# A change to a kernel

A Trainium2 kernel in raw Bass. Each change is traced through the code before it is run; then its result is given, and at the end why.

## The inputs

From the reference program:

~~~python
D_MODEL = 1024
BATCH = 1
SEQ = 2048
DEPTH = 1
DEC_BATCH = 8
DEC_SEQ = 1
PAST_LEN = 16384
PAGE_SIZE = 128
D_MIX = D_MODEL
W_A = D_MIX // 2
H_A = 4
DH_A = W_A // H_A
W_B = D_MIX - W_A
G_B = 4
DG_B = W_B // G_B
CHUNK_B = 128
MLSTM_CHUNK = 128
CONV_W = 4
QK_W = 2 * W_A
D_IN = QK_W + 2 * W_A + 2 * H_A + 2 * W_B
SPLIT_POINTS = (QK_W, QK_W + W_A, QK_W + 2 * W_A, QK_W + 2 * W_A + H_A, QK_W + 2 * W_A + 2 * H_A, QK_W + 2 * W_A + 2 * H_A + W_B)
N_GROUPS = 4
EXPERTS_PER_GROUP = 8
N_EXPERTS = N_GROUPS * EXPERTS_PER_GROUP
TOP_K_IN_GROUP = 2
D_FF_EXPERT = D_MODEL // 2
MOE_BLOCK = 128
PLE_DIM = 256
EPS = 1e-6
kernel_name = 'hymba_mlstm_chunkmlp_hmoe_step'
_drawn_inputs = setup_inputs
def setup_inputs(seed: int = 0) -> dict:
    key = jax.random.key(seed)
    ks = iter(jax.random.split(key, 48))
    def nrm(shape, scale):
        return scale * jax.random.normal(next(ks), shape, jnp.float32)
    def gain(shape):
        return 1.0 + nrm(shape, 0.05)
    f_bias = jnp.linspace(3.0, 6.0, H_A, dtype=jnp.float32)[None, :] + nrm((DEPTH, H_A), 0.1)
    return {
        'x_prompt': nrm((BATCH, SEQ, D_MODEL), 1.0),
        'x_sample': nrm((DEC_BATCH, DEC_SEQ, D_MODEL), 1.0),
        'state_C': nrm((DEPTH, DEC_BATCH, H_A, DH_A, DH_A), 0.3),
        'state_n': nrm((DEPTH, DEC_BATCH, H_A, DH_A), 0.3),
        'state_m': jax.random.uniform(next(ks), (DEPTH, DEC_BATCH, H_A), jnp.float32, -1.0, 2.0),
        'state_conv': nrm((DEPTH, DEC_BATCH, CONV_W - 1, QK_W), 1.0),
        'p_prompt': nrm((DEPTH, BATCH, SEQ, PLE_DIM), 1.0),
        'p_sample': nrm((DEPTH, DEC_BATCH, DEC_SEQ, PLE_DIM), 1.0),
        'norm_mix_g': gain((DEPTH, D_MODEL)),
        'w_in': nrm((DEPTH, D_MODEL, D_IN), D_MODEL ** -0.5),
        'conv_w': nrm((DEPTH, CONV_W, QK_W), CONV_W ** -0.5),
        'conv_b': nrm((DEPTH, QK_W), 0.02),
        'b_igate': nrm((DEPTH, H_A), 0.1),
        'b_fgate': f_bias,
        'hnorm_g': gain((DEPTH, W_A)),
        'vnorm_g': gain((DEPTH, W_B)),
        'w_s': nrm((DEPTH, G_B, CHUNK_B, CHUNK_B), CHUNK_B ** -0.5),
        'b_s': 1.0 + nrm((DEPTH, G_B, CHUNK_B), 0.1),
        'w_out': nrm((DEPTH, D_MIX, D_MODEL), D_MIX ** -0.5),
        'norm_ffn_g': gain((DEPTH, D_MODEL)),
        'router_g_w': nrm((DEPTH, D_MODEL, N_GROUPS), D_MODEL ** -0.5),
        'router_g_b': nrm((DEPTH, N_GROUPS), 0.01),
        'router_e_w': nrm((DEPTH, D_MODEL, N_EXPERTS), D_MODEL ** -0.5),
        'router_e_b': nrm((DEPTH, N_EXPERTS), 0.01),
        'w1': nrm((DEPTH, N_EXPERTS, D_MODEL, D_FF_EXPERT), D_MODEL ** -0.5),
        'w3': nrm((DEPTH, N_EXPERTS, D_MODEL, D_FF_EXPERT), D_MODEL ** -0.5),
        'w2': nrm((DEPTH, N_EXPERTS, D_FF_EXPERT, D_MODEL), D_FF_EXPERT ** -0.5),
        'w_ple': nrm((DEPTH, PLE_DIM, D_MODEL), PLE_DIM ** -0.5),
        'ple_norm_g': gain((DEPTH, D_MODEL)),
        'w_ple_gate': nrm((DEPTH, D_MODEL, D_MODEL), D_MODEL ** -0.5),
        'final_norm_g': gain((D_MODEL,)),
    }
def setup_inputs(seed=0):
    import zlib
    import numpy as np
    out = dict(_drawn_inputs(seed))
    spreads = {}
    factors = {'router_g_b': 8.0, 'router_e_b': 4.867}
    for name, (base, spread) in spreads.items():
        noise = np.random.default_rng([zlib.crc32(name.encode()), seed]).standard_normal(out[name].shape)
        drawn = base * np.exp(spread * noise) if base else spread * noise
        out[name] = __import__('jax').numpy.asarray(drawn.astype(out[name].dtype))
    for name, factor in factors.items():
        out[name] = (out[name] * factor).astype(out[name].dtype)
    return out
~~~

## The kernel

This version passes the check below. Parts that the changes do not touch are left out, as marked.

~~~python
from contextlib import ExitStack
import concourse.bass as bass
from concourse import mybir
F32 = mybir.dt.float32
F32R = mybir.dt.float32r
I32 = mybir.dt.int32
ALU = mybir.AluOpType
ACT = mybir.ActivationFunctionType
AX = mybir.AxisListType.X
P = 128
D = 1024
KD = D // P
SEQ = 2048
NT = SEQ // P
NS = 8
# ... lines 16 to 57 left out
def program(nc, a, o):
    with ExitStack() as whole:
# ... lines 60 to 98 left out
        with ExitStack() as body:
            w_hi += [body.enter_context(nc.sbuf_tensor(f"w_hi{s}", [P, PART], F32R)) for s in range(2, SLOTS)]
            w_lo += [body.enter_context(nc.sbuf_tensor(f"w_lo{s}", [P, PART], F32R)) for s in range(2, SLOTS)]
            with ExitStack() as mix_scope:
# ... lines 103 to 913 left out
                with ExitStack() as two_scope:
# ... lines 915 to 967 left out
                    (route_steps, gv_steps, rstd_h_steps, tok_steps, rank_steps, wst_ready, xr_loaded, ha_loaded,
                     h_stored, hn_stored, v_out, u_in, vb_in, gelu_sq, gelu_w, gelu_in, gelu_tanh, gelu_ready, gv_sq, gv_rstd,
                     vn_ready, z_mm, z_used, mix_ready, mix_tp, mixT_hi_ready, mixT_lo_ready, y_mm, h_ready, h_sq, h_rstd, hn_ready, hn_tp,
                     hnT_ready, log_mm, g_neg, e_diff, e_exp, oh_ready, pos_mm, idx_ready, scattered, prep2_tp, prep2_in, o_hi, o_lo) = [
                         sem(n) for n in (
                             "route_steps gv_steps rstd_h_steps tok_steps rank_steps wst_ready xr_loaded ha_loaded "
                             "h_stored hn_stored v_out u_in vb_in gelu_sq gelu_w gelu_in gelu_tanh gelu_ready gv_sq gv_rstd "
                             "vn_ready z_mm z_used mix_ready mix_tp mixT_hi_ready mixT_lo_ready y_mm h_ready h_sq h_rstd hn_ready hn_tp "
# ... lines 976 to 980 left out
                    def tiles(step, behind={}, within={}):
                        def loop(eng):
                            def run(u, r, r_next, r_last):
                                if u in within:
                                    step(u, r, r_next, r_last, within[u])
                                else:
                                    step(u, r, r_next, r_last)
# ... lines 988 to 1006 left out
                    with nc.Block() as block:
                        @block.sync
                        def _(sp_):
# ... lines 1010 to 1014 left out
                            def keep_hn(u, r):
                                sp_.wait_ge(hn_ready, u + 1)
                                sp_.dma_start(hn_dram[bass.ds(u * P, r), :], hn[0:r, :]).then_inc(hn_stored, 16)
                            def step(u, r, r_next, r_last):
                                if past(u, 0):
                                    keep_hn(u - 1, r_last)
                                if r_next == P:
                                    sp_.wait_ge(vb_mm, u + 2)
                                    load_split_x(sp_, u + 2)
                                if r_next:
                                    sp_.wait_ge(mix_tp, u + 1)
                                    if r_next == NS:
                                        sp_.wait_ge(d_ha_kept, 16)
                                    load_ha(u + 1, r_next)
                                sp_.wait_ge(h_ready, u + 1)
                                if r_next:
                                    load_rows(u + 1, r_next)
# ... lines 1032 to 1083 left out
                                sp_.dma_start(d_o8, s_dram[3]).then_inc(d_tokens, 16)
                                sp_.dma_start(d_g8, a["hnorm_g"][0, :].partition_broadcast(NS)).then_inc(d_tokens, 16)
                            def keep_samples():
                                sp_.wait_ge(d_ha, 1)
                                sp_.dma_start(ha_dram[NT * P:NT * P + NS, :], d_h8).then_inc(d_ha_kept, 16)
                            load_samples()
                            tiles(step, {2: keep_state, 3: keep_m, 4: lambda: keep_c(1), 5: lambda: keep_c(2), 6: lambda: keep_c(3), 7: lambda: keep_c(4),
                                         8: lambda: keep_c(5), 9: lambda: keep_c(6), 10: keep_row, 11: load_heads, 13: keep_samples})(sp_)
                            sp_.wait_ge(d_out, 32)
                            sp_.wait_ge(vn_ready, NTILE)
                            sp_.dma_start(o["v_s"][0].rearrange("b s (h c) -> (b s) h c", h=H), vn[0:NS, :, :]).then_inc(v_out, 16)
                            keep_hn(NT, NS)
                            sp_.wait_ge(h_stored, 16 * NTILE)
                            sp_.wait_ge(hn_stored, 16 * NTILE)
                            sp_.wait_ge(v_out, 16)
                        @block.tensor
                        def _(pe):
                            def project_u(u):
                                pe.wait_ge(x2_loaded, 32 * u + 32)
                                if past(u, 0):
                                    pe.wait_ge(u_in, u)
                                project(pe, A, 0).then_inc(u_mm, 1)
                            def project_vb(u, between=None):
                                if past(u, 0):
                                    pe.wait_ge(vb_in, u)
                                project(pe, B, 1, between=between).then_inc(vb_mm, 1)
                            def chunk_mlp(u):
                                pe.wait_ge(vn_ready, u + 1)
                                if past(u, 1):
                                    pe.wait_ge(idx_ready, u - 1)
                                for g in range(H):
                                    ins = pe.matmul(heads(SS)[:, g, :], wst[:, g, :], vn[:, g, :], start=True, stop=True)
                                ins.then_inc(z_mm, 1)
                            def hn_transposes(u, r, mixed=0):
                                pe.wait_ge(hn_ready, u + 1)
                                pe.wait_ge(mixT_lo_ready, 2 * (u + mixed) + 2)
                                transposes(pe, hn, r).then_inc(hn_tp, 1)
                            def mix_transposes(u, r):
                                pe.wait_ge(mix_ready, u + 1)
                                pe.wait_ge(ha_loaded, 16 * u + 16)
                                if isinstance(u, int) and u == NT:
                                    pe.wait_ge(mixT_lo_ready, 2 * u)
                                elif past(u, 0):
                                    pe.wait_ge(hnT_ready, 2 * u)
                                transposes(pe, mix, r).then_inc(mix_tp, 1)
                            def logits(u, r):
                                pe.wait_ge(hnT_ready, 2 * u + 2)
                                if past(u, 0):
                                    pe.wait_ge(g_neg, u)
                                for k in range(KD):
                                    ins = pe.matmul(LOG[0:r, :], hnT[:, k, 0:r], rw[:, k, :], start=(k == 0), stop=(k == KD - 1))
                                ins.then_inc(log_mm, 1)
                            def out_projection(u, between=None):
                                if past(u, 0):
                                    pe.wait_ge(h_ready, u)
                                for n in range(2):
                                    wh, wl = (b[2 + n][:, :].rearrange("p (k n) -> p k n", k=KD) for b in (w_hi, w_lo))
                                    for k in range(KD):
                                        if not past(u, 0) and k % 2 == 0:
                                            pe.wait_ge(o_lo, n * PIECES + k // 2 + 1)
                                        if n == 0 and k % 4 == 0:
                                            pe.wait_ge(mixT_hi_ready, 2 * u + k // 4 + 1)
                                        pe.matmul(Q[n][:, :], mixT_hi[:, k, :], wh[:, k, :], start=(k == 0), stop=False)
                                        pe.matmul(Q[n][:, :], mixT_hi[:, k, :], wl[:, k, :], start=False, stop=False)
                                    if n == 0:
                                        pe.wait_ge(mixT_lo_ready, 2 * u + 2)
                                    for k in range(KD):
                                        ins = pe.matmul(Q[n][:, :], mixT_lo[:, k, :], wh[:, k, :], start=False, stop=(k == KD - 1))
                                    ins.then_inc(y_mm, 1)
                                    if n == 0 and between:
                                        between()
                            def positions(u, r, z_seen):
                                pe.wait_ge(oh_ready, u + 1)
                                pe.wait_ge(z_used, z_seen)
                                pe.matmul(POS[0:r, :], tri[0:r, 0:r], taken[0:r, :], start=True, stop=False)
                                pe.matmul(POS[0:r, :], ones[:, 0:r], seen[:, :], start=False, stop=True).then_inc(pos_mm, 1)
# ... lines 1160 to 1167 stand in the diff
                                if not past(u, 0):
                                    project_vb(u + 1)
                                    pe.wait_ge(wst_ready, 1)
                                chunk_mlp(u)
                                if past(u, 0):
                                    project_vb(u + 1, lambda: hn_transposes(u - 1, r_last))
                                mix_transposes(u, r)
                                if past(u, 0):
                                    logits(u - 1, r_last)
                                out_projection(u)
                                if past(u, 0):
                                    positions(u - 1, r_last, u + 1)
                            pe.wait_ge(prep2_loaded, 32)
                            for g in range(H):
                                pe.transpose(heads(SS)[:, g, :], wsraw[:, g, :], ident[:, :])
                            pe.transpose(PS[7][:, 0:H], bsr, ident[0:H, 0:H]).then_inc(prep2_tp, 1)
                            pe.wait_ge(small_loaded, 16 * 8)
                            tiles(step)(pe)
                            hn_transposes(NT, NS)
                            logits(NT, NS)
                            pe.wait_ge(idx_ready, NT)
                            positions(NT, NS, NT)
                            pe.wait_ge(idx_ready, NTILE)
                            pe.matmul(POS, ones[:, :], seen[:, :], start=True, stop=True).then_inc(pos_mm, 1)
                        @block.scalar
                        def _(act):
                            def copy(out, in_):
                                return act.activation(out, in_, ACT.Copy)
                            def take_u(u, r, bank=A):
                                act.wait_ge(u_mm, u + 1)
                                if past(u, 0):
                                    act.wait_ge(gelu_ready, u)
                                copy(uv[0:r, 0, :], bank[0:r, :]).then_inc(u_in, 1)
                            def take_vb(u, r, bank=B):
                                act.wait_ge(vb_mm, u + 1)
                                copy(uv[0:r, 1, :], bank[0:r, :]).then_inc(vb_in, 1)
                            def mix_halves(u, r):
                                act.wait_ge(mix_tp, u + 1)
                                if past(u, 0):
                                    act.wait_ge(y_mm, 2 * u)
                                for half in range(2):
                                    copy(mixT_hi[:, 4 * half:4 * half + 4, 0:r], heads(T[half])[:, :, 0:r]).then_inc(mixT_hi_ready, 1)
                            def hn_halves(u, r):
                                act.wait_ge(hn_tp, u + 1)
                                if past(u, 0):
                                    act.wait_ge(log_mm, u)
                                for half in range(2):
                                    copy(hnT[:, 4 * half:4 * half + 4, 0:r], heads(T[half])[:, :, 0:r]).then_inc(hnT_ready, 1)
                            def gelu_t(u, r):
                                act.wait_ge(gelu_in, u + 1)
                                act.activation(gt[0:r, :, :], ge[0:r, :, :], ACT.Tanh, scale=GELU_C).then_inc(gelu_tanh, 1)
                            def v_squares(u, r):
                                act.wait_ge(gelu_ready, u + 1)
                                for h in range(H):
                                    ins = act.activation(junk[0:r, h * P:(h + 1) * P], ge[0:r, 1, h * P:(h + 1) * P], ACT.Square,
                                                         accum_out=stat[0:r, 16 + h:17 + h])
                                ins.then_inc(gv_sq, 1)
                            def square_h(u, r):
                                act.wait_ge(h_ready, u + 1)
                                act.activation(junk[0:r, :], h_sb[0:r, :], ACT.Square, accum_out=stat[0:r, 8:9]).then_inc(h_sq, 1)
                            def routing_exps(u, r):
                                act.wait_ge(g_neg, u + 1)
                                act.activation(rs[0:r, 4:8], lg[0:r, 0:NG], ACT.Exp, bias=rs[0:r, 0:1], accum_out=rs[0:r, 1:2])
                                act.wait_ge(e_diff, u + 1)
                                act.activation(rs[0:r, 9:10], rs[0:r, 8:9], ACT.Exp).then_inc(e_exp, 1)
                            def step(u, r, r_next, r_last):
                                if r_next:
                                    take_u(u + 1, r_next)
                                    if past(u, 0):
                                        hn_halves(u - 1, r_last)
                                    else:
                                        out_hi(act, 5)
                                        out_hi(act, 6)
# ... lines 1241 to 1255 stand in the diff
                            copy(wsraw[:, :, :], heads(SS)).then_inc(prep2_in, 1)
                            copy(bst[:, :], PS[7][:, 0:H]).then_inc(prep2_in, 1)
                            out_hi(act, 0)
                            gelu_t(0, P)
                            out_hi(act, 1)
                            out_hi(act, 2)
                            v_squares(0, P)
                            out_hi(act, 3)
                            out_hi(act, 4)
                            def sample_gates():
                                act.wait_ge(d_gate, 1)
                                act.activation(G(8), G(7), ACT.Exp, scale=-1.0).then_inc(d_act, 1)
                                act.wait_ge(d_act, 1)
                                act.activation(G(8), G(8), ACT.Ln, bias=1.0).then_inc(d_act, 1)
                            def sample_exps():
                                act.wait_ge(d_mt, 1)
                                act.activation(G(11, 3), G(11, 3), ACT.Exp).then_inc(d_act, 1)
                            def sample_squares():
                                act.wait_ge(d_tokens, 48)
                                for h in range(H):
                                    act.activation((d_q, d_k, d_prod, d_kw)[h][0:NS, :], d_h8[:, h * P:(h + 1) * P], ACT.Square, accum_out=G(20 + h)[0:NS])
                                act.activation(d_o8, d_o8, ACT.Tanh, scale=0.5).then_inc(d_act, 1)
                            tiles(step, {0: sample_gates, 1: sample_exps, 12: sample_squares})(act)
                            hn_halves(NT, NS)
                            routing_exps(NT, NS)
                        @block.vector
                        def _(dve):
                            TT, TS, STT = dve.tensor_tensor, dve.tensor_scalar, dve.scalar_tensor_tensor
                            def norm_h(u, r):
                                dve.wait_ge(h_rstd, u + 1)
                                if past(u, 0):
                                    dve.wait_ge(hn_stored, 16 * u)
                                    dve.wait_ge(hn_tp, u)
                                STT(hn[0:r, :], h_sb[0:r, :], stat[0:r, 9:10], gffn_b[0:r, :], ALU.mult, ALU.mult).then_inc(hn_ready, 1)
                            def mlp_out(u, r):
                                if past(u, 0):
                                    dve.wait_ge(mix_tp, u)
                                if r == P:
                                    dve.wait_ge(z_mm, u + 1)
                                    TT(zz[:, :, :], heads(SS), bst[:, :].unsqueeze(2).to_broadcast([P, H, P]), ALU.add).then_inc(z_used, 1)
                                    dve.wait_ge(z_used, u + 1)
                                else:
                                    dve.wait_ge(vn_ready, u + 1)
                                    for n, (src, op) in enumerate(((vn, ALU.mult), (zz, ALU.add))):
                                        TT(zz[0:r, :, :], src[0:r, :, :], first_s[:, n, :].unsqueeze(2).to_broadcast([r, H, P]), op).then_inc(z_used, 1)
                                        dve.wait_ge(z_used, u + n + 1)
                                STT(mix[0:r, 512:], ge[0:r, 0, :], 0.5, zz[0:r, :, :].rearrange("p h n -> p (h n)"), ALU.mult, ALU.mult).then_inc(mix_ready, 1)
                            def mix_rest(u, r):
                                for half in range(2):
                                    dve.wait_ge(mixT_hi_ready, 2 * u + half + 1)
                                    TT(mixT_lo[:, 4 * half:4 * half + 4, 0:r], heads(T[half])[:, :, 0:r],
                                       mixT_hi[:, 4 * half:4 * half + 4, 0:r].bitcast(F32), ALU.subtract).then_inc(mixT_lo_ready, 1)
                            def gelu_w3(u, r):
                                dve.wait_ge(gelu_w, u + 1)
                                TT(ge[0:r, :, :], ge[0:r, :, :], uv[0:r, :, :], ALU.mult).then_inc(gelu_in, 1)
                            def gelu(u, r):
                                dve.wait_ge(gelu_tanh, u + 1)
                                STT(ge[0:r, :, :], gt[0:r, :, :], 1.0, uv[0:r, :, :], ALU.add, ALU.mult).then_inc(gelu_ready, 1)
                            def norm_v(u, r):
                                dve.wait_ge(gv_rstd, u + 1)
                                if past(u, 0):
                                    dve.wait_ge(z_mm, u)
                                for g in range(H):
                                    ins = STT(vn[0:r, g, :], ge[0:r, 1, g * P:(g + 1) * P], stat[0:r, 20 + g:21 + g], vng_b[0:r, g * P:(g + 1) * P],
                                              ALU.mult, ALU.mult)
                                ins.then_inc(vn_ready, 1)
                            def residual(u, r):
                                dve.wait_ge(xr_loaded, 16 * u + 16)
                                if past(u, 0):
                                    dve.wait_ge(h_stored, 16 * u)
                                for n in range(2):
                                    dve.wait_ge(y_mm, 2 * u + n + 1)
                                    ins = TT(h_sb[0:r, n * 512:(n + 1) * 512], Q[n][0:r, :], xr_sb[0:r, n * 512:(n + 1) * 512], ALU.add)
                                ins.then_inc(h_ready, 1)
                            def route_1(u, r):
# ... lines 1331 to 1346 left out
                                st.settle()
                                st.do(TS(rt[0:r, 0, 0:NG], rt[0:r, 0, 0:NG], -BIG, None, ALU.add))
                                st.settle()
                                e8 = lambda ap: ap.rearrange("p (g e) -> p g e", g=NG)
                                st.do(TT(e8(rt[0:r, 1, :]), e8(e), rt[0:r, 0, 0:NG].unsqueeze(2).to_broadcast([r, NG, EPG]), ALU.add))
                                st.settle()
                                for n in range(2):
                                    top, head = rs[0:r, 10 + n:11 + n], rs[0:r, 12 + n:13 + n]
                                    logit = rt[0:r, 1 + n, :]
                                    onehot = (rt[0:r, 4, :], rt[0:r, 5, :])[n]
                                    st.do(dve.tensor_reduce(top, logit, AX, ALU.max))
                                    st.settle()
                                    st.do(STT(rt[0:r, 3, :], logit, top, rank32[0:r, :], ALU.is_equal, ALU.mult))
                                    st.settle()
                                    st.do(dve.tensor_reduce(head, rt[0:r, 3, :], AX, ALU.max))
                                    st.settle()
                                    st.do(TS(onehot, rt[0:r, 3, :], head, None, ALU.is_equal))
                                    st.settle()
                                    if n == 0:
                                        st.do(STT(rt[0:r, 2, :], onehot, -BIG, logit, ALU.mult, ALU.add))
                                        st.settle()
                                TT(rs[0:r, 8:9], rs[0:r, 11:12], rs[0:r, 10:11], ALU.subtract).then_inc(e_diff, 1)
                                st.do(dve.tensor_copy(lead[0:r, :, bass.ds(u, 1)].rearrange("p w a -> p (w a)"), rs[0:r, 12:14]))
                                TT(taken[0:r, :], rt[0:r, 4, :], rt[0:r, 5, :], ALU.add).then_inc(oh_ready, 1)
                                dve.wait_ge(e_exp, u + 1)
                                st.do(dve.reciprocal(rs[0:r, 14:15], rs[0:r, 1:2]))
                                st.do(TS(rs[0:r, 15:16], rs[0:r, 9:10], 1.0, None, ALU.add))
                                st.settle()
                                st.do(dve.reciprocal(rs[0:r, 16:17], rs[0:r, 15:16]))
                                st.settle()
                                return st
                            def route_2(u, r, st):
                                st.do(TT(rs[0:r, 17:18], rs[0:r, 16:17], rs[0:r, 14:15], ALU.mult))
                                st.settle()
                                st.do(TT(rs[0:r, 18:19], rs[0:r, 17:18], rs[0:r, 9:10], ALU.mult))
                                st.settle()
                                st.do(dve.tensor_copy(wtok[0:r, :, bass.ds(u, 1)].rearrange("p w a -> p (w a)"), rs[0:r, 17:19]))
                                dve.wait_ge(pos_mm, u + 1)
                                st.do(TT(rt[0:r, 3, :], POS[0:r, :], ecap[0:r, :], ALU.add))
                                st.settle()
                                for n in range(2):
                                    st.do(dve.tensor_tensor_reduce(rt[0:r, 1 + n, :], rt[0:r, 4 + n, :], rt[0:r, 3, :], 1.0, 0.0,
                                                                   ALU.mult, ALU.add, rs[0:r, 20 + n:21 + n]))
                                st.settle()
                                if not isinstance(u, int) or u > 0:
                                    dve.wait_ge(scattered, 32 * u)
                                st.do(dve.tensor_copy(place[0:r, :, bass.ds(u, 1)].rearrange("p w a -> p (w a)"), rs[0:r, 20:22]))
                                st.do(TT(seen[0:r, :], seen[0:r, :], taken[0:r, :], ALU.add))
                                st.settle()
                                dve.tensor_copy(idx[0:r, :], rs[0:r, 20:22]).then_inc(idx_ready, 1)
                                st.end()
                            def sample_c(c):
                                rows_ = slice(c * VC, (c + 1) * VC)
                                C = d_c[c % 2]
                                dve.wait_ge(d_state, 1)
                                if c:
                                    dve.wait_ge(d_c_steps, 3 * c)
                                TT(d_tmp, d_k.unsqueeze(1).to_broadcast([P, VC, P]), d_wv[:, rows_].unsqueeze(2).to_broadcast([P, VC, P]),
                                   ALU.mult).then_inc(d_c_steps, 1)
                                dve.wait_ge(d_c_loaded, 16 * c + 16)
                                dve.wait_ge(d_c_steps, 3 * c + 1)
                                STT(C, C, G(11), d_tmp, ALU.mult, ALU.add).then_inc(d_c_new, 1)
                                dve.wait_ge(d_c_new, c + 1)
                                TT(d_tmp, C, d_q.unsqueeze(1).to_broadcast([P, VC, P]), ALU.mult).then_inc(d_c_steps, 1)
                                dve.wait_ge(d_c_steps, 3 * c + 2)
                                dve.tensor_reduce(d_num[:, rows_], d_tmp, AX, ALU.add).then_inc(d_c_steps, 1)
                                if c == CHUNKS - 1:
                                    dve.wait_ge(d_norm, 1)
                                    dve.wait_ge(d_c_steps, 3 * CHUNKS)
                                    TS(d_row, d_num, G(18), None, ALU.mult).then_inc(d_h, 1)
                            def step(u, r, r_next, r_last, sample=None):
                                if r_next:
                                    if past(u, 0):
                                        norm_h(u - 1, r_last)
                                    mlp_out(u, r)
                                    if not past(u, 0):
# ... lines 1423 to 1432 stand in the diff
                                    out_lo(dve, 6)
                                    out_lo(dve, 7)
                                if r_next:
# ... lines 1436 to 1442 stand in the diff
                            gelu_w3(0, P)
                            out_lo(dve, 0)
                            gelu(0, P)
                            out_lo(dve, 1)
                            out_lo(dve, 2)
                            norm_v(0, P)
                            out_lo(dve, 3)
                            out_lo(dve, 4)
                            dve.wait_ge(prep2_in, 2)
# ... lines 1452 to 1458 stand in the diff
                            TS(blk[:, 0, :], POS, float(P - 1), None, ALU.add).then_inc(rank_steps, 1)
                            tl(1)
                            TS(blk[:, 1, :], blk[:, 0, :], 7, None, ALU.arith_shift_right).then_inc(rank_steps, 1)
                            tl(2)
                            TS(rt[:, 0, :], blk[:, 1, :], 1.0, None, ALU.max).then_inc(rank_steps, 1)
                            tl(3)
                            dve.tensor_tensor_scan(rt[:, 1, :], ones[:, 0:NE], rt[:, 0, :], 0.0, ALU.mult, ALU.add).then_inc(rank_steps, 1)
                            tl(4)
                            TT(rt[:, 2, :], rt[:, 1, :], rt[:, 0, :], ALU.subtract).then_inc(rank_steps, 1)
                            tl(5)
                            dve.tensor_copy(blk[:, 0, :], rt[:, 2, :]).then_inc(rank_steps, 1)
                            dve.tensor_copy(blk[:, 1, :], rt[:, 1, :]).then_inc(rank_steps, 1)
                            STT(rt[:, 3, :], rt[:, 2, :], float(P), ecap[:, :], ALU.mult, ALU.subtract).then_inc(rank_steps, 1)
                            tl(8)
                            k0 = 8
                            hot = uv[:, :, :].rearrange("p a n -> p (a n)")[:, 0:NTILE * NE].rearrange("p (t e) -> p t e", e=NE)
                            for w in range(2):
                                TT(hot, lead[:, w, :].unsqueeze(2).to_broadcast([P, NTILE, NE]),
                                   rank32[:, :].unsqueeze(1).to_broadcast([P, NTILE, NE]), ALU.is_equal).then_inc(rank_steps, 1)
                                tl(k0 + 1)
                                TT(hot, hot, rt[:, 3, :].unsqueeze(1).to_broadcast([P, NTILE, NE]), ALU.mult).then_inc(rank_steps, 1)
                                tl(k0 + 2)
                                dve.tensor_reduce(rowbase[:, w, :], hot, AX, ALU.add).then_inc(rank_steps, 1)
                                k0 += 3
                                tl(k0)
                            STT(yrow[:, :, :], rowbase[:, :, :], float(P), place[:, :, :], ALU.add, ALU.add).then_inc(rank_steps, 1)
                            tl(15)
                        @block.gpsimd
                        def _(pool):
                            def gelu_squares(u, r, between=None):
                                hold(pool, vb_in, u + 1)
                                hold(pool, u_in, u + 1)
                                if past(u, 0):
                                    hold(pool, mix_ready, u)
                                pool.tensor_tensor(ge[0:r, :, :], uv[0:r, :, :], uv[0:r, :, :], ALU.mult).then_inc(gelu_sq, 1)
                                hold(pool, gelu_sq, u + 1)
                                pool.tensor_scalar(ge[0:r, :, :], ge[0:r, :, :], GELU_A, 1.0, ALU.mult, ALU.add).then_inc(gelu_w, 1)
                                if between:
                                    between()
                                rstd(pool, r, 16, 20, H, 4 * P, gv_sq, u + 1, gv_rstd, gv_steps, 2 * u, post=0.5)
                            def rstd_h(u, r):
                                rstd(pool, r, 8, 9, 1, D, h_sq, u + 1, h_rstd, rstd_h_steps, u)
                            def scatter(u, r):
                                hold(pool, idx_ready, u + 1)
                                if past(u, 0):
                                    hold(pool, tok_steps, u)
                                for w in range(2):
                                    pool.indirect_dma_start(out=list_dram, out_offset=bass.IndirectOffsetOnAxis(ap=idx[0:r, w:w + 1], axis=0),
                                                            in_=tok[0:r, :], in_offset=None).then_inc(scattered, 16)
                            def next_tokens(u):
                                hold(pool, scattered, 32 * u + 32)
                                pool.tensor_scalar(tok[:, :], tok[:, :], float(P), None, ALU.add).then_inc(tok_steps, 1)
                            n = [0]
                            def do(ins):
                                ins.then_inc(d_steps, 1)
                                n[0] += 1
                            def settle():
                                hold(pool, d_steps, n[0])
                            TT = lambda out, a0, a1, op: pool.tensor_tensor(out, a0, a1, op)
                            TS = lambda out, a0, s0, s1_, op0, op1=None: (pool.tensor_scalar(out, a0, s0, s1_, op0, op1) if op1 else
                                                                        pool.tensor_scalar(out, a0, s0, None, op0))
                            def add_up(out, x):
                                w = P // 2
                                while w:
                                    do(TT(x[:, :, 0:w] if w > 1 else out, x[:, :, 0:w], x[:, :, w:2 * w], ALU.add))
                                    settle()
                                    w //= 2
                            def sample_abs():
                                hold(pool, d_loaded, 16 * 9)
                                do(TS(G(9), G(1), -1.0, None, ALU.mult))
                                settle()
                                TS(G(7), G(1), G(9), None, ALU.max).then_inc(d_gate, 1)
                            def sample_maxima():
                                hold(pool, d_act, 2)
                                do(TS(G(9), G(1), 0.0, None, ALU.min))
# ... lines 1534 to 1583 left out
                            def step(u, r, r_next, r_last, sample=None):
                                if past(u, 0):
                                    rstd_h(u - 1, r_last)
# ... lines 1587 to 1593 left out
                                if r_next:
                                    gelu_squares(u + 1, r_next, between)
# ... lines 1596 to 2094 left out
~~~

## The check

Each version is built for the chip and then run in the instruction-level simulator with its race detector on. The run must end, and the outputs must be finite and agree with the reference within bounds. A version can fail by a data race, a semaphore race, a deadlock, NaN or inf, wrong values, a read of memory that it has not written, or a refusal by the build. The simulator fills memory that was never written with NaN and refuses most reads of bytes that still belong to an earlier tile.

## Change 1, to the kernel above

~~~diff
--- before.py
+++ after.py
@@ -1160,8 +1160,8 @@
                             def step(u, r, r_next, r_last):
                                 if not r_next:
                                     mix_transposes(u, r)
-                                    hn_transposes(u - 1, r_last, mixed=1)
-                                    out_projection(u, lambda: logits(u - 1, r_last))
+                                    out_projection(u, lambda: hn_transposes(u - 1, r_last, mixed=1))
+                                    logits(u - 1, r_last)
                                     positions(u - 1, r_last, NT)
                                     return
                                 project_u(u + 1)
@@ -1241,15 +1241,20 @@
                                     take_vb(u + 1, r_next)
                                 if not past(u, 0):
                                     out_hi(act, 7)
-                                mix_halves(u, r)
+                                if r_next:
+                                    mix_halves(u, r)
+                                else:
+                                    hn_halves(u - 1, r_last)
                                 if not r_next:
-                                    hn_halves(u - 1, r_last)
+                                    square_h(u, r)
                                 if past(u, 0):
                                     routing_exps(u - 1, r_last)
                                 if r_next:
                                     gelu_t(u + 1, r_next)
                                     v_squares(u + 1, r_next)
-                                square_h(u, r)
+                                    if r_next == NS:
+                                        mix_halves(u + 1, r_next)
+                                    square_h(u, r)
                             take_u(0, P, T[0])
                             take_vb(0, P, T[1])
                             act.wait_ge(prep2_tp, 1)
@@ -1423,10 +1428,11 @@
                                         out_lo(dve, 5)
                                     if sample:
                                         sample()
-                                else:
-                                    mlp_out(u, r)
+                                mix_rest(u, r)
+                                if not r_next:
                                     norm_h(u - 1, r_last)
-                                mix_rest(u, r)
+                                if not r_next:
+                                    residual(u, r)
                                 if past(u, 0):
                                     st = route_1(u - 1, r_last)
                                 else:
@@ -1436,7 +1442,11 @@
                                     gelu_w3(u + 1, r_next)
                                     gelu(u + 1, r_next)
                                     norm_v(u + 1, r_next)
-                                residual(u, r)
+                                    if r_next == NS:
+                                        mlp_out(u + 1, r_next)
+                                    residual(u, r)
+                                else:
+                                    norm_h(u, r)
                                 if past(u, 0):
                                     route_2(u - 1, r_last, st)
                             dve.wait_ge(small_loaded, 16 * 8)
@@ -1452,7 +1462,6 @@
                             tiles(step, within={3: lambda: sample_c(0), 4: lambda: sample_c(1), 5: lambda: sample_c(2), 6: lambda: sample_c(3),
                                                 7: lambda: sample_c(4), 8: lambda: sample_c(5), 9: lambda: sample_c(6),
                                                 10: lambda: sample_c(7)})(dve)
-                            norm_h(NT, NS)
                             route_2(NT, NS, route_1(NT, NS))
                             dve.wait_ge(pos_mm, NTILE + 1)
                             tl = lambda k: dve.wait_ge(rank_steps, k)
~~~

### Trace

1. The diff, hunk by hunk.
 - PE, last step (u=16): `hn_transposes(15, mixed=1)` moves between the two halves of `out_projection(16)`, and `logits(15)` follows both. It touches banks T, Q, LOG and hn_tp, y_mm, log_mm.
 - ACT: `mix_halves(16)` moves into step 15, before `square_h(15)`. Step 16 becomes hn_halves(15), square_h(16), routing_exps(15). It touches mixT_hi, hnT, junk, stat.
 - DVE, first part: `mlp_out(16)` leaves the head of step 16. `mix_rest(16)` now precedes `norm_h(15)`, and `residual(16)` precedes `route_1(15)`. It touches mixT_lo, hn, h_sb.
 - DVE, second part: `mlp_out(16)` runs in step 15 before `residual(15)`, and `norm_h(16)` runs in step 16 before `route_2(15)`.
 - DVE, tail: `norm_h(NT, NS)` after the loop is removed.

2. Early and middle trips (u=0, u=7). With r_next = P, ACT still runs mix_halves, routing_exps (past u=0), gelu_t, v_squares, square_h. DVE still runs mix_rest, route_1 (past u=0), gelu, norm_v, residual, route_2 (past u=0). No wait changes there; only u=15 and u=16 differ.

3. Does ACT block in step 15 at `mix_halves(16)`? It waits mix_tp 17 and y_mm 32. y_mm 32 comes from PE out_projection(15), which needs h_ready 15, mixT_hi_ready 32 and mixT_lo_ready 32, all available. mix_tp 17 needs mix_ready 17, ha_loaded 272 and mixT_lo_ready 32. mix_ready 17 comes from the moved mlp_out(16), ahead of residual(15). Sync issues `load_ha(16)` after mix_tp 16 and before its `h_ready` 16 wait. That chain does not need square_h(15).

4. What does mlp_out(16) need? It needs mix_tp 16 and vn_ready 17. norm_v(16) needs z_mm 16 and gv_rstd 17. Pool produces the latter after gv_sq 17, and ACT increments that in v_squares(16), before mix_halves(16). Pool's earlier rstd_h(14) needs h_sq 15, from ACT step 14. No cycle arises.

5. Memory of mlp_out(16): `mix` was last read by mix_transposes(15), closed by `dve.wait_ge(mix_tp, u)` with u=16. zz was last read by the STT that raised mix_ready to 16, which mix_tp 16 implies. The new z_used increments 17 and 18 follow the 16th on the same engine, and positions(14) and positions(15) both wait for 16, the last SS evacuation. Passing that value early exposes nothing, since mlp_out(16) does not read SS.

6. mixT buffers: mix_halves(16) overwrites mixT_hi columns 0:8. y_mm 32 comes after both PE halves of tile 15, and those required mixT_lo_ready 32, so DVE's reads are finished too. mix_rest(16) starts on mixT_hi_ready 33, which lies after y_mm 32, so overwriting mixT_lo is ordered.

7. PE step 16: out_projection(16) waits h_ready 16 (residual(15) in step 15), mixT_hi_ready 33 and 34, mixT_lo_ready 34, then gives y_mm 33. hn_transposes(15) waits hn_ready 16 and mixT_lo_ready 34. DVE gives 34 in mix_rest(16), then norm_h(15) gives hn_ready 16 before residual(16) asks for y_mm 33. There is no circular wait, and the T banks are free of mix readers.

8. norm_h(15) needs h_rstd 16: residual(15), square_h(15), Pool rstd_h(15). ACT reaches square_h(15) after mix_halves(16), which step 3 cleared. Its hn writes wait hn_stored 240 and hn_tp 15.

9. Does residual(16) overwrite h_sb too early? It waits h_stored 256 and xr_loaded 272. The second half waits y_mm 34, behind hn_transposes(15) and hence hn_ready 16. The first half waits only y_mm 33, which does not imply that norm_h(15) finished reading h_sb. Both instructions are on DVE, and the new pair is a read followed by a write. The Trainium skill calls the VectorE queue strict FIFO and warns that its drain does not make a read-after-write safe. This pair is not read-after-write; the later stream writes locations that the earlier one already took in. Whether the detector demands a semaphore here is not stated, so a small risk remains.

10. square_h(16) waits h_ready 17, hence y_mm 34 and norm_h(15) complete. Pool may then rewrite stat column 9 without disturbing norm_h(15). junk is also ordered after square_h(15), through h_rstd 16 observed by DVE before residual(16).

11. ACT step 16: hn_halves(15) waits hn_tp 16 and log_mm 15. logits(15) follows with hnT_ready 32 and g_neg 15. route_1(15) then raises g_neg 16 and e_diff 16. ACT has passed square_h(16), whose h_ready 17 came from residual(16) ahead of route_1(15), so e_exp 16 arrives.

12. norm_h(16) waits h_rstd 17, hn_stored 256 and hn_tp 16. Sync does keep_hn(15) at the start of step 16, and hn_tp 16 is given mid-projection. The removed tail call had the same waits.

13. Can Pool produce h_rstd 17 before route_2(15)? `scatter(15)` holds idx_ready 16, which now comes after norm_h(16) on DVE. If Pool issued scatter(15) ahead of rstd_h(16), a cycle would close. The rest of Pool's step and its tail are left out, so this order cannot be decided from the printed lines.

14. An earlier norm_h(16) lets PE run hn_transposes(16) and logits(16) while route_2(15) reads POS. Do LOG and POS share a bank? The waits `z_used` in positions and `idx_ready` in chunk_mlp suggest that POS shares SS's bank. A, B, T, Q and SS would leave PS[7] for LOG, though the definitions are left out. LOG itself is guarded by g_neg 16. T is free because logits(15) already waited hnT_ready 32. hn_halves(16) waits log_mm 16, and positions(16) waits idx_ready 16.

15. The added calls use operand shapes already used by the same engines, with r=8 for tile 16. No new name or unwritten range appears.

16. Weighing: no printed line gives a failure. The riskiest new access is residual(16)'s first half over h_sb after norm_h(15), closed by VectorE's in-order queue. The main unseen risk is a deadlock through Pool's scatter order. The forecast is a pass with moderate confidence.

Verdict before the run: it passes the check (chance of passing: 62 in 100).

### Result

The version failed with a data race.

~~~text
RaceCondition: Single-core race (core 0)
WRITE(h_sb) without proper synchronization with prior op READ(h_sb) which is DVE instruction #2079, but this WRITE is only synchronized with DVE instructions through #2078.
Prior Instruction I-5280 : DVE TensorScalarPtr wait:S[hn_tp]>=15 out=[dt.float32@shared_set+4096:[[5120, 128], [1, 1024]]] in=[dt.float32@h_sb_set:[[1024, 128], [1, 1024]], dt.float32@stat_set+9:[[64, 128], [1, 1]], dt.float32@small_set:[[2048, 128], [1, 1024]]] op0=AluOpType.mult reverse0=False op1=AluOpType.mult reverse1=False apply_transpose=False is_tensor_scalar_addr=False is_scalar_tensor_tensor=True is_tensor_tensor_scan=False negate_second_output=False  update:S[hn_ready]++1
Current Instruction I-5284 : DVE TensorTensor wait:S[y_mm]>=33 out=[dt.float32@h_sb_set:[[1024, 8], [1, 512]]] in=[dt.float32@bank5_set:[[512, 8], [1, 512]], dt.float32@xr_sb_set:[[1024, 8], [1, 512]]] op=AluOpType.add 
~~~

## Trying a fix

Step 9 named this pair and let it pass. I-5280 is `norm_h(15)` reading h_sb (hn_tp 15, 128 rows); I-5284 is the first half of `residual(16)` writing it (y_mm 33, 8 rows). DVE must wait for its own hn_ready 16, because that order needs a completion.

~~~diff
--- before.py
+++ after.py
@@ -1433,4 +1433,5 @@
                                     norm_h(u - 1, r_last)
                                 if not r_next:
+                                    dve.wait_ge(hn_ready, u)
                                     residual(u, r)
                                 if past(u, 0):
~~~

With u = 16 the wait asks for hn_ready 16, which norm_h(15) raises earlier on DVE without needing anything later, so it adds no cycle and orders the whole read before the write. The next increment, 17, follows it on the same engine. The remaining risk is the one of step 13: a hidden deadlock if Pool's unprinted order puts scatter(15), which holds idx_ready 16, before rstd_h(16). That keeps the chance moderate. Chance of passing: 62 in 100.

The patched version passed the check.

The run confirms that ordering the first half of `residual(16)` after `norm_h(15)` clears the race, and the version passes, though it was not run on a chip. The patch cures the fault. It gives up only the chance for that first half to start before `norm_h(15)` completes; the second half was already behind it through `y_mm` 34. The feared Pool deadlock did not appear, though Pool's unprinted order stays unknown.

## Why change 1 failed

The check wants a semaphore chain or an explicit drain for a DVE write after a DVE read; the message shows that queue order does not count. Before the change, `hn_transposes(u - 1, r_last, mixed=1)` stood ahead of `out_projection`, so `y_mm` 33 implied `hn_ready` 16. The old place of `residual(16)` gave a second cover: `route_1(15)` ran first on DVE, and its `dve.wait_ge(e_exp, u + 1)` is met only after ACT's `hn_halves(15)`, which waits for `hn_tp` 16 and so for `hn_ready` 16. The change removed both covers.

Harm on a chip is unclear: the Trainium skill gives VectorE a strict FIFO, and the stale same-engine reads it reports follow writes. Not run on a chip.

The trace in hindsight. Step 9 excused the pair as "a read followed by a write", and step 16 called it "closed by VectorE's in-order queue". That assumed that issue order satisfies the race detector for a write after a read.

The printed code argued otherwise. In `sample_c`, `dve.wait_ge(d_c_steps, 3 * c)` stands under `if c:` before a DVE instruction overwrites `d_tmp`, which the previous chunk's `tensor_reduce` on the same engine only read. The kernel uses a semaphore in just this kind of pair. Step 1 had also noted that `hn_transposes` now sits between the two halves of `out_projection`, but no step asked what the old position gave to `y_mm` 33, or what the wait for `e_exp` in `route_1(15)` gave to `residual(16)`.

Step 13 left a Pool cycle open as the main risk. The patched version keeps `norm_h(16)` ahead of `route_2(15)` and its run ends, so no such deadlock exists in it.

To carry over. When a wait moves behind a semaphore increment that it used to precede, or a write moves ahead of waits that stood between it and an earlier access of the same buffer, recompute which instructions the waits left before the write prove finished. If the earlier access is not covered, expect this check to report a race even on VectorE's in-order queue.
